# A change to a kernel

A Trainium2 kernel in raw Bass. Each change is traced through the code before it is run; then its result is given, and at the end why.

## The inputs

From the reference program:

~~~python
D_MODEL = 2048
BATCH = 1
SEQ = 256
DEPTH = 1
HEAD_DIM = 64
Q_BLOCK = 128
RMS_EPS = 1e-6
MASK_VALUE = -1e30
ALIBI_MAX_EXP = 8.0
FOX_HEADS = 7
NSA_HEADS = 8
NSA_KV_GROUPS = 2
NSA_CMP_LEN = 32
NSA_CMP_STRIDE = 16
NSA_SEL_BLOCK = 64
NSA_TOP_N = 16
NSA_WINDOW = 512
NSA_FORCE_SCORE = 1e4
DIL_CONFIGS = ((128, 1), (512, 4), (2048, 16))
DIL_HEADS_PER_GROUP = 3
DIL_HEADS = DIL_HEADS_PER_GROUP * len(DIL_CONFIGS)
DIFF_HEADS = 4
DIFF_QK_DIM = 64
DIFF_V_DIM = 2 * DIFF_QK_DIM
MIX_WIDTH = (FOX_HEADS + NSA_HEADS + DIL_HEADS) * HEAD_DIM + DIFF_HEADS * DIFF_V_DIM
D_FF = ((8 * D_MODEL + 3 * 256 - 1) // (3 * 256)) * 256
NSA_KV = NSA_KV_GROUPS * HEAD_DIM
N_IN = sum(w for _, w in IN_SPLITS)
CHUNK = 64
N_MEM = 256
NORM_EPS = 1e-6
NEG_INF = -1e30
A_HEADS = 8
A_HEAD_DIM = 128
A_WIDTH = A_HEADS * A_HEAD_DIM
A_LEFT_CHUNKS = 8
A_BAND = (A_LEFT_CHUNKS + 1) * CHUNK
REL_CLIP = 128
B_HEADS = 16
B_HEAD_DIM = 64
B_WIDTH = B_HEADS * B_HEAD_DIM
DECAY_LORA = 64
def setup_inputs(seed=0):
    out = dict(first_inputs(seed))
    for name, value in second_inputs(seed + 1).items():
        if name != "x":
            out[name + "_2"] = value
    return out
def setup_inputs(seed=0):
    import zlib
    import numpy as np
    out = dict(_drawn_inputs(seed))
    spreads = {}
    factors = {'norm_mix_g': 8.0,
     'norm_ffn_g': 7.757,
     'fox_f_bias': 3.138,
     'nsa_cmp_pos': 6.67,
     'diff_lambda': 3.861,
     'diff_subln_g': 8.0,
     'a_q_g_2': 8.0,
     'a_k_g_2': 8.0,
     'b_mu_w_2': 64.0,
     'b_k_k_2': 64.0,
     'b_k_a_2': 11.862,
     'b_ln_b_2': 22.434,
     'mem_norm_g_2': 8.0,
     'c_q_g_2': 8.0,
     'c_k_g_2': 8.0,
     'a_rel_bias_2': 8.0,
     'b_w2_2': 5.679,
     'b_ln_w_2': 4.788}
    for name, (base, spread) in spreads.items():
        noise = np.random.default_rng([zlib.crc32(name.encode()), seed]).standard_normal(out[name].shape)
        drawn = base * np.exp(spread * noise) if base else spread * noise
        out[name] = jnp.asarray(drawn.astype(out[name].dtype))
    for name, factor in factors.items():
        out[name] = (out[name] * factor).astype(out[name].dtype)
    return out
~~~

## The kernel

This version passes the check below. Parts that the changes do not touch are left out, as marked.

~~~python
import concourse.bass as bass
from concourse import mybir
from contextlib import ExitStack
import numpy as np
P = 128
SEQ = 256
TT = SEQ // P
D = 2048
KT = D // P
DH = 64
FOX, NSA, DIL, DIFF = 7, 8, 9, 4
N_CMP = 15
CMP_LEN, CMP_STRIDE = 32, 16
D_FF = 5632
KF = D_FF // P
CH = 512
LOAD = KT * CH
# ... lines 18 to 21 left out
F32R = mybir.dt.float32r
# ... lines 23 to 29 stand in the diff
    for name, n in (("mem", 4), ("w_in", 12), ("ada_b", N_ADA - N_EARLY), ("w_out", 4), ("ffn", 22), ("down", 12),
                    ("c_q", 2), ("a_qk", 4), ("a_v", 2), ("b_in", 6), ("z_in", 6), ("gates", 12),
                    ("ups", 6), ("w_o", 4)):
        PLAN[name] = (at, n)
# ... lines 34 to 38 left out
    at = 0
# ... lines 40 to 44 left out
N_ALIBI, N_DIL = 8, 9
N_TAB = N_ALIBI + N_DIL + 1
TAB_W = 3 * P
# ... lines 48 to 54 left out
         + [("diff", t, DIFF_Q + t, DIFF_K + t) for t in range(4)])
# ... lines 56 to 63 stand in the diff
N_BLOCK1 = PLAN["c_q"][0]
RING = 4
FILL = PLAN["a_qk"][0]
# ... lines 67 to 74 stand in the diff
          + [(PLAN["w_out"][0] + nb, q) for nb, q in W_OUT_ORDER]
          + [(PLAN[name][0] + i, q) for name, per in (("ffn", 4), ("down", 0))
             for i in range(PLAN[name][1]) for q in range(per or (4, 4, 3)[i % 3])])
# ... lines 78 to 80 left out
LORA = END1 + N_C_Q
UPS_ORDER = (0, 2, 1)
def source_of(g):
    if g < END1:
        return STREAM[g]
    load, q = divmod(g - END1 - (g > LORA), 4)
    load += N_BLOCK1
    i = load - PLAN["ups"][0]
    if 0 <= i < 6:
        load = PLAN["ups"][0] + 2 * UPS_ORDER[i // 2] + i % 2
    return load, q
def unit_of(load, q=0):
    if load >= N_BLOCK1:
        g = END1 + 4 * (load - N_BLOCK1) + q
        return g + (g >= LORA)
    return UNIT_AT[load, q]
# ... lines 97 to 102 left out
FILL_BANKS = (0, 1, 6)
def plan_fill():
# ... lines 105 to 108 left out
    end = unit_of(FILL + N_FILL)
# ... lines 110 to 125 left out
        first, first_low = (at_mm[v, 0], at_mm[v, 8]) if v < end else (len(order) - 1, len(order) - 1)
        for half in range(2):
# ... lines 128 to 130 left out
    for load in range(FILL, FILL + N_FILL):
        last = unit_of(load, 3)
        for m in range(TT):
            i = at_mm[last, 12 * m + 11]
            evict[order[min(i + m, len(order) - 1)]].append((load, m))
# ... lines 136 to 145 stand in the diff
    u, q = HOSTED, 0
    for n in range(N_STEPS):
        left = STEP_MM[n]
# ... lines 149 to 161 left out
        first, first_low = (at_mm[v, 0], at_mm[v, 8]) if v < LAST_HOSTED else (N_STEPS - 1, N_STEPS - 1)
        for half in range(2):
# ... lines 164 to 166 left out
    for k, (i, q, of) in enumerate(HOSTED_UNITS):
        if q == of - 1:
            for m in range(TT):
# ... lines 170 to 182 stand in the diff
        return N_ALIBI + N_DIL if n < FOX else N_ALIBI + n - FOX
# ... lines 184 to 192 left out
def constants():
# ... lines 194 to 201 left out
    tabs = np.zeros((N_TAB, SEQ, SEQ), np.float32)
    for i in range(N_ALIBI):
        tabs[i] = np.where(dist >= 0, -np.float32(2.0 ** (-(i + 1))) * dist, NEG)
# ... lines 205 to 212 left out
    end = np.arange(N_CMP) * CMP_STRIDE + CMP_LEN - 1
# ... lines 214 to 228 left out
    at, r = 0, {}
# ... lines 230 to 255 left out
def hybrid_blocks(nc, A, out):
    ctx = ExitStack()
    with ctx:
# ... lines 259 to 264 left out
        Wb = sb("weights", 2, LOAD)
        xT = sb("xT", KT, SEQ)
        h = sb("h", TT, D)
        xn = sb("xn", TT, D)
        arena = sb("arena", 22000)
        cst = sb("cst", N_CONST)
        misc = sb("misc", 870)
# ... lines 272 to 284 stand in the diff
            return cst[:, a:a + n]
# ... lines 286 to 292 left out
        early = arena[:, 12288:12288 + LOAD].rearrange("p (k n) -> p k n", n=CH)
        qk = arena[:, 0:8192].rearrange("p (t s) -> p t s", s=SEQ)
        tm = arena[:, 8192:12288].rearrange("p (m n) -> p m n", m=TT)
        tabs = arena[:, 12288:12288 + N_TAB * TAB_W].rearrange("p (t w) -> p t w", w=TAB_W)
        at = 12288 + N_TAB * TAB_W
# ... lines 298 to 301 left out
        ada_acc = arena[:, at:at + CH]
# ... lines 303 to 311 left out
        xT_flat = xT[:].rearrange("p k s -> p (k s)")
# ... lines 313 to 323 left out
        h_lo_b = parts("h_low_b", at_byte["xn"] + 4 * 3072, KF - LO_A, SEQ)
        def h_low(k):
            return h_lo_a[:, k:k + 4] if k < LO_A else h_lo_b[:, k - LO_A:k - LO_A + 4]
# ... lines 327 to 335 stand in the diff
        PIECE_AT = {4 + i * 82 // N_LATE: 8 * N_MID + i for i in range(N_LATE)}
        ADA_SUM_AT = {v + 1: N_EARLY + i // 8 for v, i in PIECE_AT.items() if i % 8 == 7}
        ADA_READ_AT = {v + 2: N_EARLY + i // 8 for v, i in PIECE_AT.items() if i % 8 == 7}
# ... lines 339 to 359 left out
        ada_tmp = sb("ada_tmp", CH)
# ... lines 361 to 364 left out
        fd_part = [arena[:, at:at + 1024].rearrange("p (m n) -> p m n", m=TT) for at in (0, 1024, 4096, 5120)]
        S = {n: sem(n) for n in (
# ... lines 367 to 373 stand in the diff
            "lam_in", "lam_exp", "o_ready", "subln_ready", "diff_in", "g_diag", "g_sum", "g_row_ready",
# ... lines 375 to 382 left out
        UNIT_IN = [S[f"unit_in{i}"] for i in range(RING)]
# ... lines 384 to 396 stand in the diff
            return N_CMP if PAIRS[p][0] == "cmp" else P * (qt + 1)
        AH, CHD, BH = 8, 4, 16
        W3 = 1024
        def tokens(at, n=W3):
# ... lines 401 to 466 left out
        ring_lo = parts("unit_low", wb_byte, RING, UNIT)
        unit_hi = parts("unit_high", wb_byte + 4 * RING * UNIT, 2, UNIT)
# ... lines 469 to 475 stand in the diff
        ya_hi, ya_lo = (parts(name, at_byte["arena"] + 4 * at, 4, 1024)
# ... lines 477 to 1364 left out
                V.tensor_tensor(added, added, psum[:, 4:6, 0:P].rearrange("p c (m n) -> p m c n", m=TT), ALU.add).then_inc(s_["qt"], 1)
# ... lines 1366 to 1497 left out
        for name, count in (("mem", 4), ("w_in", N_DENSE), ("w_out", 4), ("ffn", 22), ("down", 4), ("c_q", 2), ("ups", 12),
                            ("w_o", 4)):
# ... lines 1500 to 1502 left out
        def _(sp):
# ... lines 1504 to 1513 left out
            for g in range(N_UNITS):
                if g < RING:
                    sp.wait_ge(s_["mem_done"], 16 - RING + g + 1)
                else:
                    sp.wait_ge(s_["unit_done"], g - RING + 1)
                if g == LORA:
                    src = A["lora_w"].rearrange("p k n -> p (k n)")
                else:
                    load, q = source_of(g)
# ... lines 1523 to 1528 left out
                sp.dma_start(stored[:, :, c], h[:, :, c]).then_inc(s_["out_stored"], 16)
# ... lines 1530 to 1573 stand in the diff
            step = Steps(act, s_["act_step"])
            rounds = [0]
            def copy(out_, in_, scale=1.0):
                return nc.scalar.activation(out_, in_, ACT.Copy, scale=scale)
# ... lines 1578 to 1583 left out
            def read_transposes(n_tiles, scale=None, bias=None, dst=None, factor=1.0):
                dst = xT if dst is None else dst
                for r in range(n_tiles // 2):
                    bank = TRB + rounds[0] % 2
# ... lines 1588 to 1605 left out
            def split_transposes(n_tiles, dst, scale=None, bias=None, first=0):
                for r in range(first // 2, (first + n_tiles) // 2):
                    bank = TRB + rounds[0] % 2
                    rounds[0] += 1
                    act.wait_ge(s_["tr_ready"], rounds[0])
                    src = psum[:, bank].rearrange("p (k s) -> p k s", k=2)
                    if scale is None:
                        ins = copy(dst[:, 2 * r:2 * r + 2], src)
                    elif bias is not None:
                        for j in range(2):
                            k = 2 * r + j
                            ins = nc.scalar.activation(dst[:, k], src[:, j], ACT.Identity,
                                                       bias=bias[:, k:k + 1], scale=scale[:, k:k + 1])
                    else:
                        for j in range(2):
                            k = 2 * r + j
                            ins = copy(dst[:, k], src[:, j], scale=scale[:, k:k + 1])
                    ins.then_inc(s_["z_split"], 1)
# ... lines 1624 to 1647 left out
            nc.scalar.activation(c_act[:], v_("c"), ACT.Tanh, scale=0.5).then_inc(s_["c_exp"], 1)
# ... lines 1649 to 1660 left out
            square_sums(h, 1)
# ... lines 1662 to 1670 stand in the diff
            for q in range(2, 4):
                split_transposes(KT // 4, z_hi, scale_col, mod[:, 0:16], first=q * 4)
                high(q)
            def projected(pos):
                i = W_IN_ORDER[pos]
                act.wait_ge(s_["unit_done"], 4 * pos + 4)
                src = psum[:, 2 * (pos % 2):2 * (pos % 2) + 2]
                if i < 8:
                    copy(qk[:, 4 * i:4 * i + 4], src.rearrange("p b (c s) -> p (b c) s", s=SEQ),
                         scale=DH ** -0.5 if i < 4 else 1.0).then_inc(s_["acc_free"], 1)
                    return
                if i == 8:
                    act.wait_ge(s_["mem_saved"], 16)
                copy(tm[:, :, (i - 8) * CH:(i - 7) * CH], src).then_inc(s_["acc_free"], 1)
# ... lines 1685 to 1726 left out
            def read_probT(n):
# ... lines 1728 to 1733 left out
                copy(probT(n)[0:rows_, :, 0:w],
                     psum[0:rows_, TRB].rearrange("p (j k) -> p j k", j=2)[:, :, 0:w]).then_inc(s_["pt_ready"], 1)
# ... lines 1736 to 1738 left out
            def hosted_high(g, half):
                if half == 0:
                    act.wait_ge(UNIT_IN[g % RING], 16 * (g // RING + 1))
                    act.wait_ge(s_["unit_done"], g - 1)
                c = slice(half * UNIT // 2, (half + 1) * UNIT // 2)
                copy(unit_hi[:, g % 2, c], ring[:, g % RING, c]).then_inc(s_["unit_high" if half else "hosted_half"], 1)
            def hosted_read(i, m, g):
                if m == 0:
                    act.wait_ge(s_["hosted_done"], i + 1)
# ... lines 1748 to 1758 stand in the diff
                copy(z_hi[:, 2 * r:2 * r + 2], psum[:, bank].rearrange("p (k s) -> p k s", k=2)).then_inc(s_["z_split"], 1)
            for n in range(N_STEPS):
# ... lines 1761 to 1771 left out
                    nc.scalar.activation(dil_e[:], dil_e[:], ACT.Exp).then_inc(s_["dil_exp"], 1)
# ... lines 1773 to 1783 stand in the diff
            def read_g_row(n):
                act.wait_ge(s_["g_sum"], n + 1)
                copy(g_row2 if n else g_row, psum[:, 4:8].rearrange("p b n -> p (b n)")).then_inc(s_["g_row_ready"], 1)
# ... lines 1787 to 1796 left out
            act.wait_ge(s_["mod_ready"], 22)
# ... lines 1798 to 1817 left out
        def _(pe):
            rounds = [0]
            def transposes(src, n_tiles, first=0):
                for r in range(first // 2, (first + n_tiles) // 2):
                    bank = TRB + rounds[0] % 2
                    if rounds[0] >= 2:
                        pe.wait_ge(s_["tr_free"], rounds[0] - 1)
                    rounds[0] += 1
                    for j in range(2):
                        for m in range(TT):
                            k = 2 * r + j
                            ins = nc.tensor.transpose(psum[:, bank, (2 * j + m) * P:(2 * j + m + 1) * P],
                                                      src[:, m, k * P:(k + 1) * P], ident)
                    ins.then_inc(s_["tr_ready"], 1)
# ... lines 1832 to 1878 left out
            def ada_sum(i):
                if i < N_EARLY:
                    pe.wait_ge(s_["early_used"], 2 * i + 2)
                    if i:
                        pe.wait_ge(s_["mod_ready"], i + (i > 8))
                else:
                    pe.wait_ge(s_["piece_used"], 8 * (i - N_EARLY + 1))
                    pe.wait_ge(s_["mod_ready"], i + 1 + (i >= N_EARLY + N_MID))
                for j in range(4):
                    ins = nc.tensor.matmul(psum[:, ada_bank(i), j:j + 1],
                                           ada_buf(i)[:, j * P:(j + 1) * P], ones[:, 0:1], start=True, stop=True)
                ins.then_inc(s_["ada_sum"], 1)
# ... lines 1891 to 1893 left out
            pe.wait_ge(s_["tr_free"], rounds[0])
# ... lines 1895 to 1905 left out
            def x_ready(c):
                if c == 0:
                    pe.wait_ge(s_["norm_ready"], 4)
# ... lines 1909 to 1915 stand in the diff
                        transposes(xn, KT // 4)
# ... lines 1917 to 1919 left out
            def cmp_hidden():
                pe.wait_ge(s_["w1_in"], 32)
# ... lines 1922 to 1928 left out
                ins.then_inc(s_["cmp_hidden"], 1)
# ... lines 1930 to 1932 left out
            for pos in range(1, N_DENSE):
                pe.wait_ge(s_["acc_free"], acc + pos + 1)
                for q in range(4):
# ... lines 1936 to 1939 left out
                    slot = 4 * (pos - 1) + q
# ... lines 1941 to 1959 left out
            def scores(n):
# ... lines 1961 to 1965 left out
                else:
                    pe.wait_ge(s_["acc_free"], acc + N_DENSE + 2)
                if p == GROUPS[0][0]:
# ... lines 1969 to 1974 stand in the diff
                    key = kcT[r, :] if kind == "cmp" else qk[r, k, 0:nk]
                    ins = nc.tensor.matmul(psum[:, SB + j, 0:nk], qk[r, q, qs], key, start=True,
                                           stop=not (kind == "fd" and 2 * t + j < FOX))
                for j in range(2):
                    f = 2 * t + j
                    if kind == "fd" and f < FOX:
                        bank = psum[:, SB + j, 0:nk]
# ... lines 1982 to 1999 left out
            def values(n):
# ... lines 2001 to 2005 left out
                pe.wait_ge(s_["pt_ready"], n + 1)
                if p == GROUPS[g][0]:
                    if G >= 2:
                        pe.wait_ge(s_["pv_read"], G - 1)
# ... lines 2010 to 2016 stand in the diff
                    pe.wait_ge(s_["hosted_free"], 4)
# ... lines 2018 to 2029 left out
            def hosted(n):
                for g, a, b in HOSTED_PE[n]:
# ... lines 2032 to 2038 stand in the diff
                        m, part, k = u // 12, u // 4 % 3, u % 4
                        w, x = ((whi, z_hi), (whi, z_lo), (wlo, z_hi))[part]
                        if u == 8:
# ... lines 2042 to 2048 stand in the diff
                            elif j == 2:
# ... lines 2050 to 2063 stand in the diff
                    for m in range(TT):
                        k = 2 * r + j
                        ins = nc.tensor.transpose(psum[:, bank, (2 * j + m) * P:(2 * j + m + 1) * P],
                                                  o[:, m, k * P:(k + 1) * P], ident)
                ins.then_inc(s_["tr_ready"], 1)
            for n in range(N_STEPS):
                hosted(n)
# ... lines 2071 to 2093 stand in the diff
                    of = diag2 if n else diag
                    ins = nc.tensor.matmul(psum[:, 4 + b], ones, of[:, 4 * b:4 * b + 4].rearrange("p k n -> p (k n)"),
                                           start=True, stop=True)
                ins.then_inc(s_["g_sum"], 1)
            def w_out_unit(k, first, last):
                nb, q = W_OUT_ORDER[len(W_OUT_ORDER) - 8 + k]
                unit(LAST_HOSTED + k, 4 * q, 2 * (nb % 2), first, last, z_hi, z_lo)
            pe.wait_ge(s_["scored"], N_ATT)
# ... lines 2102 to 2111 stand in the diff
            g_rows(0)
# ... lines 2113 to 2145 left out
        def _(dve):
# ... lines 2147 to 2166 left out
            def split_transposes(n_tiles, hi, lo, scale=None, first=0):
                for r in range(first // 2, (first + n_tiles) // 2):
                    bank = TRB + z_rounds[0] % 2
                    z_rounds[0] += 1
                    dve.wait_ge(s_["z_split"], z_rounds[0])
                    src = psum[:, bank].rearrange("p (k s) -> p k s", k=2)
                    if scale is None:
                        ins = V.tensor_tensor(lo[:, 2 * r:2 * r + 2], src, hi[:, 2 * r:2 * r + 2].bitcast(F32), ALU.subtract)
                    else:
                        for j in range(2):
                            k = 2 * r + j
                            ins = V.scalar_tensor_tensor(lo[:, k], src[:, j], scale[:, k:k + 1], hi[:, k].bitcast(F32),
                                                         ALU.mult, ALU.subtract)
                    ins.then_inc(s_["tr_free"], 1)
            def split_affine(bias, first):
                for r in range(first // 2, first // 2 + 2):
                    bank = TRB + z_rounds[0] % 2
# ... lines 2184 to 2191 left out
                    V.tensor_tensor(z_lo[:, 2 * r:2 * r + 2], z_full[:, 2 * r:2 * r + 2], z_hi[:, 2 * r:2 * r + 2].bitcast(F32),
                                    ALU.subtract).then_inc(s_["tr_free"], 1)
# ... lines 2194 to 2198 left out
            def ada_part(k0, k1):
                n_early = ada_n[0]
# ... lines 2201 to 2207 stand in the diff
                            dve.wait_ge(s_["ada_sum"], n_early - 1)
                        ins = V.tensor_scalar(acc_, early[:, 0], c_act[:, 0:1], None, ALU.mult)
                    else:
                        if k == KT // 2:
                            dve.wait_ge(s_["early_used"], 2 * n_early + 1)
                        else:
                            dve.wait_ge(s_["ada_step"], ada_steps[0])
                        ins = V.scalar_tensor_tensor(acc_, early[:, k], c_act[:, k:k + 1], acc_, ALU.mult, ALU.add)
                    if (k + 1) % (KT // 2) == 0:
                        ins.then_inc(s_["early_used"], 1)
                    else:
                        ins.then_inc(s_["ada_step"], 1)
# ... lines 2220 to 2231 stand in the diff
                            dve.wait_ge(s_["ada_step"], ada_steps[0])
                        else:
                            dve.wait_ge(s_["piece_used"], i)
                        ins = V.scalar_tensor_tensor(acc_, ada_piece(i)[:, j], c_act[:, k:k + 1], acc_, ALU.mult, ALU.add)
                    if j:
                        ins.then_inc(s_["piece_used"], 1)
                    else:
                        ins.then_inc(s_["ada_step"], 1)
                        ada_steps[0] += 1
            def ada_read(i):
                dve.wait_ge(s_["ada_sum"], i + 1)
                a = VEC["ada_b"][0]
                V.tensor_tensor(mod[:, 4 * i:4 * i + 4], psum[:, ada_bank(i), 0:4], vec[:, a + 4 * i:a + 4 * i + 4],
                                ALU.add).then_inc(s_["mod_ready"], 1)
# ... lines 2246 to 2253 left out
            V.tensor_copy(lam[:, 3:4], lam[:, 0:1]).then_inc(s_["lam_in"], 1)
# ... lines 2255 to 2273 stand in the diff
            dve.wait_ge(s_["lam_exp"], 1)
# ... lines 2275 to 2278 left out
            def fox_logits():
# ... lines 2280 to 2283 left out
                V.scalar_tensor_tensor(fe[:], fz[:], -1.0, fz[:], ALU.mult, ALU.min).then_inc(s_["f_abs"], 1)
            def fox_logs():
                dve.wait_ge(s_["f_ln"], 2)
                step(V.tensor_scalar(fz[:], fz[:], 0.0, None, ALU.min)); step.wait()
                V.tensor_tensor(logf[:], fz[:], fe[:], ALU.subtract).then_inc(s_["logf_ready"], 1)
# ... lines 2289 to 2306 left out
            def gelu_out():
# ... lines 2308 to 2321 stand in the diff
                    slot = 4 * (pos - 1) + q
                    low(4 * pos + q)
                    if slot in ADA_READ_SLOT:
# ... lines 2325 to 2334 stand in the diff
                nk = keys(n)
# ... lines 2336 to 2338 left out
                elif n == 0:
                    dve.wait_ge(s_["tabs_in0"], 16)
                if (qt, p) == (0, GROUPS[2][0]):
                    dve.wait_ge(s_["tabs_in1"], 16)
# ... lines 2343 to 2356 left out
            def items(x, w):
                return x.rearrange("p (i d) -> p i d", d=w)
# ... lines 2359 to 2366 left out
            def finish(G):
# ... lines 2368 to 2371 left out
                if g <= 1:
                    V.tensor_copy(o[:, qt, 512 * g:512 * g + 512], bank_of(G)).then_inc(s_["pv_read"], 1)
                    if g == 0:
# ... lines 2375 to 2384 left out
                        dve.wait_ge(s_["pv_read"], G + 1)
# ... lines 2386 to 2390 left out
                if g <= 4:
                    branch = {2: 1, 3: 2, 4: 0}[g]
                    step(V.tensor_tensor(f, f, gate[:, qt, branch * 8:branch * 8 + 8], ALU.mult)); step.wait()
# ... lines 2394 to 2403 stand in the diff
                ff = f.rearrange("p (h a) -> p h a", a=2)
                step(V.tensor_scalar(ff[:, :, 1], ff[:, :, 1], lam[:, 2:3], None, ALU.mult)); step.wait()
                tmp = ada_tmp.rearrange("p (h a d) -> p h a d", h=2, a=2)
                V.tensor_tensor(items(ada_tmp, 2 * DH), items(bank_of(G), 2 * DH),
                                f.unsqueeze(2).broadcast_to([P, 4, 2 * DH]), ALU.mult).then_inc(s_["pv_read"], 1)
                dve.wait_ge(s_["pv_read"], G + 1)
                c0 = 1536 + (g - 5) * 256
                dst = o[:, qt, c0:c0 + 256].rearrange("p (h d) -> p h d", h=2)
                step(V.tensor_tensor(dst, tmp[:, :, 0], tmp[:, :, 1], ALU.add)); step.wait()
# ... lines 2413 to 2439 left out
            def bank_round(r, bank):
                z_rounds[0] += 1
                dve.wait_ge(s_["z_split"], z_rounds[0])
                V.tensor_tensor(z_lo[:, 2 * r:2 * r + 2], psum[:, bank].rearrange("p (k s) -> p k s", k=2),
                                z_hi[:, 2 * r:2 * r + 2].bitcast(F32), ALU.subtract).then_inc(s_["tr_free"], 1)
            def o_made():
                step.wait()
                V.tensor_copy(small0[:, 0:1], cst[:, 0:1]).then_inc(s_["o_ready"], 1)
            for n in range(N_ATT + 4):
# ... lines 2449 to 2457 left out
                if n - 4 in GROUP_END:
# ... lines 2459 to 2462 left out
                        diff_sums(qt)
# ... lines 2464 to 2472 stand in the diff
                    ada_read(MID_SUM[n])
            dve.wait_ge(s_["mod_ready"], 21)
            V.scalar_tensor_tensor(scale_col[:], mod[:, 64:80], 1.0, v_("norm_ffn"), ALU.add, ALU.mult)\
                .then_inc(s_["mod_ready"], 1)
# ... lines 2477 to 2480 left out
            def residual(name, n, nb):
                acc = FIRST_ACC[name]
                row, tmp = (g_row2, g_tmp2) if n else (g_row, fd_part[nb])
# ... lines 2484 to 2560 left out
    def put(name, w, first=0):
# ... lines 2562 to 2564 left out
    early = ada[:N_EARLY].reshape(N_EARLY, P, 2, LOAD // 2).transpose(0, 2, 1, 3)
# ... lines 2566 to 2573 left out
    for nb in range(4):
# ... lines 2575 to 2578 left out
    const, tabs = constants()
    vec = np.zeros((P, N_VEC), np.float32)
    def vput(name, a):
        at, n = VEC[name]
# ... lines 2583 to 2609 left out
    at = PLAN["ups"][0]
# ... lines 2611 to 2618 left out
    index = np.where(k // 64 <= q // 64, np.clip(q - k, -128, 128) + 128, 257)
# ... lines 2620 to 2639 left out
    A = {k: nc.dram_tensor(f"in_{k}", v.shape, F32, kind="ExternalInput").ap() for k, v in arrays.items()}
# ... lines 2641 to 2644 left out
~~~

## The check

Each version is built for the chip and then run in the instruction-level simulator with its race detector on. The run must end, and the outputs must be finite and agree with the reference within bounds. A version can fail by a data race, a semaphore race, a deadlock, NaN or inf, wrong values, a read of memory that it has not written, or a refusal by the build. The simulator fills memory that was never written with NaN and refuses most reads of bytes that still belong to an earlier tile.

## Change 1, to the kernel above

~~~diff
--- before.py
+++ after.py
@@ -23,7 +23,7 @@
 ALU = mybir.AluOpType
 ACT = mybir.ActivationFunctionType
 AX = mybir.AxisListType.X
-N_ADA, N_EARLY, N_FIRST_ADA, N_MID = 24, 17, 8, 3
+N_ADA, N_EARLY, N_MID = 24, 8, 12
 PLAN = {}
 def plan_loads():
     at = 0
@@ -56,8 +56,8 @@
 NPAIR = len(PAIRS)
 GROUPS = [range(0, 4), range(4, 8), range(8, 12), range(12, 16), range(16, 20), range(20, 22), range(22, 24)]
 GROUP_OF = {p: g for g, r in enumerate(GROUPS) for p in r}
-GROUP_SEQ = ([(qt, g) for qt in range(TT) for g in (1, 0)] + [(0, g) for g in (2, 3, 4, 5, 6)]
-             + [(1, g) for g in (2, 5, 6, 3, 4)])
+GROUP_SEQ = [(0, 1), (0, 0), (1, 1), (1, 0), (0, 4), (0, 2), (0, 3), (1, 2), (1, 3), (0, 5), (0, 6), (1, 5), (1, 6), (1, 4)]
+NSA_FIRST = (4, 2)
 UNIT_ORDER = [(qt, p) for qt, g in GROUP_SEQ for p in GROUPS[g]]
 N_ATT = len(UNIT_ORDER)
 UNIT = LOAD // 4
@@ -67,8 +67,8 @@
 N_FILL, N_PRE, PRE_MM = 30, 160, 12
 F_AV, F_B, F_Z, F_ZB, F_G = 4, 6, 12, 16, 18
 W_IN_USED = 288
-W_IN_ORDER = (7, 8, 0, 1, 2, 3, 4, 5, 6, 9, 10, 11)
-N_DENSE = 10
+W_IN_ORDER = (7, 8, 0, 1, 4, 5, 2, 9, 10, 11, 3, 6)
+N_DENSE = 8
 W_OUT_ORDER = ([(nb, q) for nb in range(4) for q in range(2)]
                + [(1, 3), (0, 3), (0, 2), (1, 2), (2, 2), (2, 3), (3, 2), (3, 3)])
 STREAM = ([(PLAN["w_in"][0] + i, q) for i in W_IN_ORDER for q in range(4)]
@@ -136,10 +136,11 @@
     return parts, ahead, high, low, evict
 FILL_PE, FILL_AHEAD, FILL_HIGH, FILL_LOW, FILL_EVICT = plan_fill()
 HOSTED = 4 * N_DENSE
-HOSTED_UNITS = [(i, q, 4) for i in range(2) for q in range(4)] + [(2 + nb, q, 2) for nb in range(4) for q in range(2)]
+HOSTED_LOADS = W_IN_ORDER[N_DENSE:]
+HOSTED_UNITS = [(i, q, 4) for i in range(4) for q in range(4)] + [(4 + nb, q, 2) for nb in range(4) for q in range(2)]
 LAST_HOSTED = HOSTED + len(HOSTED_UNITS)
-N_STEPS = N_ATT + 3
-STEP_MM = [12] * 8 + [6] * 16 + [7] * 24 + [8] * 3
+N_STEPS = N_ATT + 4
+STEP_MM = [12] * 32 + [9] * 16 + [8] * 3 + [24]
 def plan_hosted():
     parts = [[] for _ in range(N_STEPS)]
     at_mm = {}
@@ -170,13 +171,13 @@
                 evict[min(at_mm[HOSTED + k, 12 * m + 11] + m, N_STEPS - 1)].append((i, m, HOSTED + k))
     return parts, high, low, evict
 HOSTED_PE, HOSTED_HIGH, HOSTED_LOW, HOSTED_EVICT = plan_hosted()
-ADA_COUNT = [(k + 1) * 9 // 2 - k * 9 // 2 for k in range(32)]
-ADA_END = [next(k for k in range(32) if (k + 1) * 9 // 2 >= 16 * (m + 1)) for m in range(N_EARLY - N_FIRST_ADA)]
-ADA_SUM_SLOT = {k + 2: N_FIRST_ADA + m for m, k in enumerate(ADA_END)}
-ADA_READ_SLOT = {k + 4: N_FIRST_ADA + m for m, k in enumerate(ADA_END)}
-MID_PIECE = {(2 * i if i < 12 else 26 + (i - 12) * 18 // 11): i for i in range(8 * N_MID)}
+SLOT_PIECE = [range(k * 65 // 28, (k + 1) * 65 // 28) for k in range(28)]
+MID_PIECE = {**{n: 65 + n for n in range(15)}, **{32 + k: 80 + k for k in range(16)}}
+ADA_END = [next(k for k in range(28) if 8 * m + 7 in SLOT_PIECE[k]) for m in range(8)]
+ADA_SUM_SLOT = {min(k + 2, 27): N_EARLY + m for m, k in enumerate(ADA_END)}
+ADA_READ_SLOT = {min(k + 4, 27): N_EARLY + m for m, k in enumerate(ADA_END[:-1])}
 MID_SUM = {n + 2: N_EARLY + i // 8 for n, i in MID_PIECE.items() if i % 8 == 7}
-FD_ROUNDS, DIFF_ROUNDS = (20, 21, 22, 23), (48, 49)
+FD_ROUNDS = (28, 29, 30, 31)
 def table_of(kind, t, j):
     if kind == "fd":
         n = 2 * t + j
@@ -272,13 +273,13 @@
         psum = ctx.enter_context(nc.psum_tensor("psum", [P, 8, CH], F32))
         ACC, TRB, OB = 0, 4, 6
         def ada_buf(i):
-            if i % 2 == 0 and i < N_EARLY or N_EARLY <= i < N_EARLY + N_MID:
-                return ada_acc
-            return ada_tmp[:]
+            if i < 16 and i % 2 or i >= N_EARLY + N_MID:
+                return ada_tmp[:]
+            return ada_acc
         def ada_bank(i):
             if N_EARLY <= i < N_EARLY + N_MID:
-                return TRB
-            return OB if i < N_FIRST_ADA or i >= N_EARLY else TRB + 1
+                return TRB + 1 if i < 16 else TRB
+            return OB
         early2 = Wb[:, 1].rearrange("p (k n) -> p k n", n=CH)
         def const(name):
             a, n = CONST[name]
@@ -327,9 +328,12 @@
         xn_flat = xn[:].rearrange("p m n -> p (m n)")
         silu_g, gu = xn_flat[:, 0:1024], xn_flat[:, 1024:2048].rearrange("p (m n) -> p m n", m=TT)
         def ada_piece(i):
-            if i < 12:
-                return xn[:, 0, 1024:2048].rearrange("p (k n) -> p k n", n=CH)
-            at = xT_flat[:, 3072:4096] if i < 8 * N_MID else xn_flat[:, 2048:3072]
+            if i < 80:
+                at = arena[:, 12288 + i % 3 * 1024:12288 + (i % 3 + 1) * 1024]
+            elif i < 8 * N_MID:
+                at = (xT_flat[:, 3072:4096], Wb[:, 1, 3 * UNIT:3 * UNIT + 1024], Wb[:, 1, 3 * UNIT + 1024:4 * UNIT])[i % 3]
+            else:
+                at = xn_flat[:, 2048:3072]
             return at.rearrange("p (k n) -> p k n", n=CH)
         N_PIECES = 8 * (N_ADA - N_EARLY)
         N_LATE = N_PIECES - 8 * N_MID
@@ -367,7 +371,7 @@
             "x_in", "vec_in", "const_in", "mem_unit0", "mem_unit1", "mem_unit2", "mem_unit3", "mem_done", "mem_in1", "acc_free",
             "dve_step", "act_step", "ada_step", "ada_sum", "mod_ready",
             "c_exp", "stat_ready", "root_ready", "norm_ready", "tr_ready", "tr_free",
-            "tabs_in0", "tabs_in1", "w1_in", "early_in0", "early_in1", "early_in2", "early_in3", "early_used", "mem_saved", "piece_in", "piece_used", "gate_exp", "gate_done", "f_abs", "f_ln", "logf_ready",
+            "tabs_in0", "tabs_in1", "w1_in", "ada_in0", "ada_in1", "ada_in2", "ada_in3", "early_used", "mem_saved", "piece_used", "gate_exp", "gate_done", "f_abs", "f_ln", "logf_ready",
             "crow_sum", "crow_ready",
             "blk_ready", "cmp_hidden", "cmp_exp_in", "cmp_exp", "gelu_ready", "cmp_out", "kc_ready",
             "scores", "scored", "exps", "pt_sum", "pt_ready", "pv", "pv_read", "dil_in", "dil_exp",
@@ -384,13 +388,11 @@
         s_ = S
         block = ctx.enter_context(nc.Block())
         def early_of(n):
-            if n >= N_FIRST_ADA:
-                return early, 0, N_FIRST_ADA // 2 + n - N_FIRST_ADA
             return (early2 if n % 2 else early), 2 * (n % 2), n // 2
         small0 = small(2)
         GROUP_END = [UNIT_ORDER.index((qt, GROUPS[g][-1])) for qt, g in GROUP_SEQ]
         DIL_AT = [GROUP_END[GROUP_SEQ.index((qt, 0))] for qt in range(TT)]
-        DIFF_AT = [GROUP_END[GROUP_SEQ.index((qt, 6))] + 6 for qt in range(TT)]
+        DIFF_AT = [GROUP_END[GROUP_SEQ.index((qt, 6))] + 5 for qt in range(TT)]
         SB, OBS1 = 2, (5, 7)
         def keys(n):
             qt, p = UNIT_ORDER[n]
@@ -469,7 +471,7 @@
         z_lo = parts("z_low", wb_byte + 4 * (RING + 2) * UNIT, KT, SEQ)
         prob = arena[:, 19440:20464].rearrange("p (b j k) -> p b j k", b=2, j=2)
         def probT(n):
-            at = xn[:, 1, 1024:2048] if n < 36 else xT_flat[:, 2048:3072]
+            at = xn[:, 1, 1024:2048] if n < 32 else xT_flat[:, 2048:3072]
             return at.rearrange("p (b j k) -> p b j k", b=2, j=2)[:, n % 2]
         z_full = Wb[:, 1].rearrange("p (a k s) -> p a k s", a=2, s=SEQ)[:, 1]
         z_hi = parts("z_high", at_byte["xT"], KT, SEQ)
@@ -1530,44 +1532,37 @@
             sp.wait_ge(s_["out_stored"], 64)
         @block.gpsimd
         def _(pool):
-            def early_half(n, half):
-                k = slice(half * KT // 2, (half + 1) * KT // 2)
-                return pool.dma_start(early[:, k], A["ada_early"][n, half].rearrange("p (k n) -> p k n", n=CH))
             pool.dma_start(mem_x[:, 0], A["mem"][0:P]).then_inc(s_["mem_in"], 16)
-            for n in range(N_FIRST_ADA + 1):
+            for n in range(N_EARLY):
                 buf, which, _ = early_of(n)
                 for half in range(2):
                     if n >= 2:
                         pool.wait_ge(s_["early_used"], 2 * (n - 2) + half + 1)
                     k = slice(half * KT // 2, (half + 1) * KT // 2)
                     pool.dma_start(buf[:, k], A["ada_early"][n, half].rearrange("p (k n) -> p k n", n=CH))\
-                        .then_inc(s_[f"early_in{which + half}"], 16)
-            def early_loads(first, last):
-                with pool.Fori(first, last) as n:
-                    for half in range(2):
-                        pool.wait_ge(s_["early_used"], n * 2 + (half - 1))
-                        early_half(n, half).then_inc(s_[f"early_in{half}"], 16)
+                        .then_inc(s_[f"ada_in{which + half}"], 16)
             pool.wait_ge(s_["acc_free"], FIRST_ACC["mem"] + 4 + 2)
             pool.dma_start(mem_dram, arena[:, 8192:8192 + TT * D]).then_inc(s_["mem_saved"], 16)
             pool.wait_ge(s_["tr_ready"], 16)
             for half in range(2):
                 nc.gpsimd.dma_start(cmp_w1[half * DH:half * DH + DH], A["cmp_w1"]).then_inc(s_["w1_in"], 16)
-            early_loads(N_FIRST_ADA + 1, N_EARLY)
             n_tabs = A["tabs"].shape[1]
+            a = N_ALIBI * TAB_W
             pool.wait_ge(s_["early_used"], 2 * N_EARLY)
-            for half, (a, b) in enumerate(((N_ALIBI * TAB_W, n_tabs), (0, N_ALIBI * TAB_W))):
-                nc.gpsimd.dma_start(arena[:, 12288 + a:12288 + b], A["tabs"][:, a:b]).then_inc(s_[f"tabs_in{half}"], 16)
+            nc.gpsimd.dma_start(arena[:, 12288 + a:12288 + n_tabs], A["tabs"][:, a:n_tabs]).then_inc(s_["tabs_in0"], 16)
             for i in range(N_PIECES):
-                if i:
+                if i == 80:
+                    pool.wait_ge(s_["piece_used"], 80)
+                    nc.gpsimd.dma_start(arena[:, 12288:12288 + a], A["tabs"][:, 0:a]).then_inc(s_["tabs_in1"], 16)
+                    pool.wait_ge(s_["unit_done"], HOSTED + 4 * len(HOSTED_LOADS))
+                elif i >= 8 * N_MID:
                     pool.wait_ge(s_["piece_used"], i)
-                else:
-                    pool.wait_ge(s_["cmp_hidden"], 1)
-                if i == 12:
-                    pool.wait_ge(s_["unit_done"], unit_of(PLAN["w_in"][0] + 11, 3) + 1)
+                elif i >= 3:
+                    pool.wait_ge(s_["piece_used"], i - 2)
                 if i == 8 * N_MID:
                     pool.wait_ge(s_["tr_ready"], R_FFN)
                 src = A["loads"][PLAN["ada_b"][0] + i // 8][:, (i % 8) * 2 * CH:(i % 8 + 1) * 2 * CH]
-                pool.dma_start(ada_piece(i), src.rearrange("p (k n) -> p k n", n=CH)).then_inc(s_["piece_in"], 16)
+                pool.dma_start(ada_piece(i), src.rearrange("p (k n) -> p k n", n=CH)).then_inc(s_[f"ada_in{i % 3}"], 16)
             pool_block2(pool)
         @block.scalar
         def _(act):
@@ -1662,9 +1657,9 @@
             read_mem(1)
             read_mem(2)
             base, acc = PLAN["w_in"][0], FIRST_ACC["w_in"]
-            act.wait_ge(s_["early_used"], 2 * N_FIRST_ADA)
+            act.wait_ge(s_["early_used"], 2 * N_EARLY)
             high(0)
-            act.wait_ge(s_["mod_ready"], N_FIRST_ADA + 1)
+            act.wait_ge(s_["mod_ready"], N_EARLY + 1)
             split_transposes(KT // 2, z_hi, scale_col, mod[:, 0:16])
             high(1)
             read_mem(3)
@@ -1748,11 +1743,15 @@
                 else:
                     act.wait_ge(s_["unit_done"], g + 1)
                 src = psum[:, FILL_BANKS[(2 * i + m) % 3]]
-                if i < 2:
-                    w = W_IN_USED if i else CH
-                    copy(tm[:, m, (2 + i) * CH:(2 + i) * CH + w], src[:, 0:w]).then_inc(s_["hosted_free"], 1)
+                load = HOSTED_LOADS[i] if i < len(HOSTED_LOADS) else None
+                if load is None:
+                    copy(fd_part[i - len(HOSTED_LOADS)][:, m], src).then_inc(s_["hosted_free"], 1)
+                elif load >= 8:
+                    w = W_IN_USED if load == 11 else CH
+                    copy(tm[:, m, (load - 8) * CH:(load - 8) * CH + w], src[:, 0:w]).then_inc(s_["hosted_free"], 1)
                 else:
-                    copy(fd_part[i - 2][:, m], src).then_inc(s_["hosted_free"], 1)
+                    copy(qk[:, 4 * load + 2 * m:4 * load + 2 * m + 2], src.rearrange("p (c s) -> p c s", s=SEQ),
+                         scale=DH ** -0.5 if load < 4 else 1.0).then_inc(s_["hosted_free"], 1)
             def bank_round(r, bank):
                 rounds[0] += 1
                 act.wait_ge(s_["tr_ready"], rounds[0])
@@ -1773,11 +1772,10 @@
                 if n in DIFF_AT:
                     diff_root(DIFF_AT.index(n))
                 if n in FD_ROUNDS:
-                    act.wait_ge(s_["unit_done"], unit_of(PLAN["w_in"][0] + 11, 1) + 1)
-                    bank_round(FD_ROUNDS.index(n), FILL_BANKS[1])
-                if n in DIFF_ROUNDS:
-                    act.wait_ge(s_["unit_done"], unit_of(PLAN["w_in"][0] + 11, 3) + 1)
-                    bank_round(6 + DIFF_ROUNDS.index(n), TRB)
+                    act.wait_ge(s_["unit_done"], unit_of(PLAN["w_in"][0] + HOSTED_LOADS[-1], 1) + 1)
+                    bank_round(FD_ROUNDS.index(n), FILL_BANKS[2])
+                if n == N_ATT + 2:
+                    split_transposes(KT // 4, z_hi, first=12)
             split_transposes(KT // 4, z_hi, first=8)
             high(LAST_HOSTED + 2)
             high(LAST_HOSTED + 3)
@@ -1909,7 +1907,7 @@
                     pe.wait_ge(s_["tr_free"], KT // 2)
             for u in range(16):
                 if u == 15:
-                    ada_sum(N_FIRST_ADA - 1)
+                    ada_sum(N_EARLY - 1)
                 if u >= 14:
                     if u == 14:
                         x_ready(0)
@@ -1969,6 +1967,8 @@
                     pe.wait_ge(s_["crow_ready"], 2)
                 if kind == "cmp":
                     pe.wait_ge(s_["kc_ready"], 2)
+                if (qt, p) == (0, GROUPS[5][0]):
+                    pe.wait_ge(s_["hosted_free"], 8)
                 qs = slice(qt * P, qt * P + P)
                 for j in range(2):
                     r = slice(j * DH, j * DH + DH)
@@ -2010,7 +2010,7 @@
                     elif G == 1:
                         pe.wait_ge(s_["kc_ready"], 2)
                     else:
-                        pe.wait_ge(s_["mod_ready"], N_EARLY + 1)
+                        pe.wait_ge(s_["mod_ready"], 17)
                 if (qt, p) == (0, 3):
                     pe.wait_ge(s_["hosted_free"], 2)
                 if (qt, p) == (0, GROUPS[5][0]):
@@ -2032,7 +2032,8 @@
                     i, q, of = HOSTED_UNITS[g - HOSTED]
                     whi = unit_hi[:, g % 2].rearrange("p (k n) -> p k n", n=CH)
                     wlo = ring_lo[:, g % RING].rearrange("p (k n) -> p k n", n=CH)
-                    width = W_IN_USED if i == 1 else CH
+                    load = HOSTED_LOADS[i] if i < len(HOSTED_LOADS) else None
+                    width = W_IN_USED if load == 11 else CH
                     if a == 0:
                         pe.wait_ge(s_["unit_high"], g + 1)
                     for u in range(a, b):
@@ -2042,7 +2043,7 @@
                             pe.wait_ge(s_["unit_low"], g + 1)
                         j = 2 * i + m
                         if q == 0 and u in (0, 12):
-                            if j == 4:
+                            if j == 2 * len(HOSTED_LOADS):
                                 pe.wait_ge(s_["tr_free"], rounds[0])
                             if j >= 3:
                                 pe.wait_ge(s_["hosted_free"], j - 2)
@@ -2050,14 +2051,22 @@
                                 pe.wait_ge(s_["kc_ready"], 1)
                             else:
                                 pe.wait_ge(s_["acc_free"], acc + N_DENSE + 1)
-                        ins = mm(psum[:, FILL_BANKS[j % 3], 0:width], x[:, 4 * q + k, m * P:(m + 1) * P], w[:, k, 0:width],
-                                 start=(q == 0 and u in (0, 12)), stop=(q == of - 1 and u in (11, 23)), skip_group_check=True)
+                        bank = psum[:, FILL_BANKS[j % 3]]
+                        first, last = q == 0 and u in (0, 12), q == of - 1 and u in (11, 23)
+                        if load is not None and load < 8:
+                            for c in range(2):
+                                cs = slice((2 * m + c) * P, (2 * m + c + 1) * P)
+                                ins = mm(bank[:, c * SEQ:(c + 1) * SEQ], w[:, k, cs], x[:, 4 * q + k],
+                                         start=(first and c == 0), stop=last, skip_group_check=True)
+                        else:
+                            ins = mm(bank[:, 0:width], x[:, 4 * q + k, m * P:(m + 1) * P], w[:, k, 0:width],
+                                     start=first, stop=last, skip_group_check=True)
                         if q == of - 1 and u == 11:
                             ins.then_inc(s_["hosted_done"], 1)
                     if b == PER_UNIT:
                         ins.then_inc(s_["unit_done"], 1)
-            def bank_round(r, bank, ready):
-                pe.wait_ge(s_["o_ready"], ready)
+            def bank_round(r, bank):
+                pe.wait_ge(s_["o_ready"], 1)
                 pe.wait_ge(s_["tr_free"], rounds[0])
                 rounds[0] += 1
                 for j in range(2):
@@ -2071,23 +2080,24 @@
                 if n < N_ATT:
                     scores(n)
                 if 2 <= n < N_ATT + 2:
-                    if n - 1 in DIFF_ROUNDS:
-                        pe.wait_ge(s_["tr_free"], rounds[0])
                     if n - 1 in MID_SUM:
                         pe.wait_ge(s_["mod_ready"], MID_SUM[n - 1] + 2)
                     transpose_probs(n - 2)
-                if n >= 3:
+                if 3 <= n < N_ATT + 3:
                     values(n - 3)
                 if n in FD_ROUNDS:
                     if n == FD_ROUNDS[0]:
-                        pe.wait_ge(s_["hosted_free"], 2)
-                    bank_round(FD_ROUNDS.index(n), FILL_BANKS[1], 1)
-                if n in DIFF_ROUNDS or n in MID_SUM:
+                        pe.wait_ge(s_["hosted_free"], 6)
+                    bank_round(FD_ROUNDS.index(n), FILL_BANKS[2])
+                if n in MID_SUM:
                     pe.wait_ge(s_["pt_ready"], n - 1)
-                if n in DIFF_ROUNDS:
-                    bank_round(6 + DIFF_ROUNDS.index(n), TRB, 2)
-                if n in MID_SUM:
                     ada_sum(MID_SUM[n])
+                if n == N_ATT + 2:
+                    pe.wait_ge(s_["o_ready"], 2)
+                    pe.wait_ge(s_["pt_ready"], N_ATT)
+                    pe.wait_ge(s_["mod_ready"], N_EARLY + N_MID + 1)
+                    pe.wait_ge(s_["pv_read"], len(GROUP_SEQ) - 1)
+                    transposes(o, KT // 4, 12)
             def g_rows(n):
                 pe.wait_ge(s_["g_diag"], n + 1)
                 for b in range(4):
@@ -2102,10 +2112,8 @@
             pe.wait_ge(s_["tr_free"], rounds[0])
             w_out_unit(0, True, False)
             pe.wait_ge(s_["o_ready"], 3)
-            pe.wait_ge(s_["pv_read"], len(GROUP_SEQ))
-            pe.wait_ge(s_["pt_ready"], N_ATT)
             transposes(o, KT // 4, 8)
-            pe.wait_ge(s_["hosted_free"], 2 * 6)
+            pe.wait_ge(s_["hosted_free"], 2 * (len(HOSTED_LOADS) + 4))
             w_out_unit(1, True, False)
             pe.wait_ge(s_["tr_free"], rounds[0])
             w_out_unit(2, False, True)
@@ -2201,7 +2209,7 @@
                 early, which, nth = early_of(n_early)
                 for k in range(k0, k1):
                     if k % (KT // 2) == 0:
-                        dve.wait_ge(s_[f"early_in{which + k // (KT // 2)}"], 16 * (nth + 1))
+                        dve.wait_ge(s_[f"ada_in{which + k // (KT // 2)}"], 16 * (nth + 1))
                     acc_ = ada_buf(n_early)
                     if k == 0:
                         if n_early >= 2:
@@ -2220,12 +2228,13 @@
                         ada_steps[0] += 1
                 ada_n[0] += k1 == KT
             def ada_pieces(i):
-                dve.wait_ge(s_["piece_in"], 16 * (i + 1))
+                n = N_EARLY + i // 8
+                dve.wait_ge(s_[f"ada_in{i % 3}"], 16 * (N_EARLY // 2 + i // 3 + 1))
                 for j in range(2):
                     k = 2 * (i % 8) + j
-                    acc_ = ada_buf(N_EARLY + i // 8)
+                    acc_ = ada_buf(n)
                     if k == 0:
-                        dve.wait_ge(s_["ada_sum"], N_EARLY + i // 8)
+                        dve.wait_ge(s_["ada_sum"], n if n > 16 else n - 1)
                         ins = V.tensor_scalar(acc_, ada_piece(i)[:, 0], c_act[:, 0:1], None, ALU.mult)
                     else:
                         if j:
@@ -2255,19 +2264,19 @@
             V.tensor_scalar(v_("subln"), v_("subln"), 1.0 - LAM_INIT, None, ALU.mult).then_inc(s_["subln_ready"], 1)
             rms(0)
             scale_tokens(mem_x)
-            for i in range(N_FIRST_ADA):
+            for i in range(N_EARLY):
                 ada_part(0, KT)
                 if i:
                     ada_read(i - 1)
                 if i == 4:
                     rms(1)
                     scale_tokens(h)
-            ada_read(N_FIRST_ADA - 1)
-            dve.wait_ge(s_["mod_ready"], N_FIRST_ADA)
+            ada_read(N_EARLY - 1)
+            dve.wait_ge(s_["mod_ready"], N_EARLY)
             V.scalar_tensor_tensor(scale_col[:], mod[:, 16:32], 1.0, v_("norm_mix"), ALU.add, ALU.mult)\
                 .then_inc(s_["mod_ready"], 1)
             dve.wait_ge(s_["mod_ready"], 9)
-            dve.wait_ge(s_["early_used"], 2 * N_FIRST_ADA)
+            dve.wait_ge(s_["early_used"], 2 * N_EARLY)
             for q in range(4):
                 split_affine(mod[:, 0:16], 4 * q)
                 low(q)
@@ -2308,14 +2317,6 @@
                 dve.wait_ge(s_["cmp_exp"], 1)
                 step(V.tensor_scalar(z[4], z[3], 0.5, 0.5, ALU.mult, ALU.add)); step.wait()
                 V.tensor_tensor(z[5], z[4], z[0], ALU.mult).then_inc(s_["gelu_ready"], 1)
-            def ada_run(count):
-                while count:
-                    k = ada_at[0]
-                    end = min(KT, k + count)
-                    ada_part(k, end)
-                    count -= end - k
-                    ada_at[0] = end % KT
-            ada_at = [0]
             beside = {(1, 3): blocks, (2, 3): fox_logits, (3, 1): gelu_in, (3, 3): fox_logs, (4, 0): gelu_out}
             for pos in range(1, N_DENSE):
                 for q in range(4):
@@ -2325,10 +2326,11 @@
                         ada_read(ADA_READ_SLOT[slot])
                     if (pos, q) in beside:
                         beside[pos, q]()
-                    if slot < len(ADA_COUNT):
-                        ada_run(ADA_COUNT[slot])
+                    for i in SLOT_PIECE[slot]:
+                        ada_pieces(i)
             low(HOSTED)
             low(HOSTED + 1)
+            ada_read(2 * N_EARLY - 1)
             def score(n):
                 qt, p = UNIT_ORDER[n]
                 kind, t, _, _ = PAIRS[p]
@@ -2394,10 +2396,11 @@
                     dst = items(o[:, qt, 1024:1536], DH)
                     if g == 4:
                         step(V.tensor_scalar(f, f, const("valid")[:, qt:qt + 1], None, ALU.mult)); step.wait()
-                    tmp = items(ada_tmp if g > 2 else o[:, qt, 1024:1536], DH)
+                    add = g != NSA_FIRST[qt]
+                    tmp = items(ada_tmp if add else o[:, qt, 1024:1536], DH)
                     V.tensor_tensor(tmp, items(bank_of(G), DH), f.unsqueeze(2).broadcast_to([P, 8, DH]), ALU.mult)\
                         .then_inc(s_["pv_read"], 1)
-                    if g > 2:
+                    if add:
                         dve.wait_ge(s_["pv_read"], G + 1)
                         step(V.tensor_tensor(dst, dst, tmp, ALU.add)); step.wait()
                     return
@@ -2464,9 +2467,9 @@
                     if qt == 1 and g in (0, 4):
                         o_made()
                 if n in FD_ROUNDS:
-                    bank_round(FD_ROUNDS.index(n), FILL_BANKS[1])
-                if n in DIFF_ROUNDS:
-                    bank_round(6 + DIFF_ROUNDS.index(n), TRB)
+                    bank_round(FD_ROUNDS.index(n), FILL_BANKS[2])
+                if n == N_ATT + 2:
+                    split_transposes(KT // 4, z_hi, z_lo, first=12)
                 if n in MID_PIECE:
                     ada_pieces(MID_PIECE[n])
                 if n in MID_SUM:
~~~

### Trace

1. Hunks in order.
- Constants: N_EARLY 17→8, N_MID 3→12.
- Orders: GROUP_SEQ reordered, NSA_FIRST added, W_IN_ORDER changed, N_DENSE 10→8.
- Hosting: four projection loads hosted (10, 11, 3, 6), N_STEPS 52, new STEP_MM.
- SLOT_PIECE, MID_PIECE and the ADA slots are redefined; FD_ROUNDS moves to 28–31 on bank 6; DIFF_ROUNDS goes.
- `ada_buf`, `ada_bank` and `ada_piece` get new homes; semaphores `ada_in0..3` replace `early_in*` and `piece_in`.
- `early_of`, DIFF_AT (+5) and the probT switch (32).
- Pool: loops and waits rewritten.
- ACT: hosted eviction into `qk`, the diff transpose rounds at n=50.
- PE: the same, plus new waits in `scores` and the tail, and a changed wait in `values`.
- DVE: pieces in the dense slots, the `add` flag.

2. Counts. STEP_MM sums to 384+144+24+24=576, and 24 units of 24 give 576; its length is 32+16+3+1=52=N_ATT+4. SLOT_PIECE covers 0..64, and MID_PIECE covers 65..79 at n=0..14 and 80..95 at n=32..47. 8*N_MID is 96, so no piece is missing.

3. Ada slots. ADA_END is 3, 6, 10, 13, 17, 20, 24, 27. The sums fall in slots 5, 8, 12, 15, 19, 22, 26, 27, without collision; the reads are 7, 10, 14, 17, 21, 24, 27, then `ada_read(2*N_EARLY - 1)` = 15. Could slot 27 lock? DVE does `ada_read(14)`, which needs PE's sum 14 (slot 26), then pieces 62..64. Sum 15 on PE needs piece_used 64 and mod_ready 16, which read 14 provides. Piece 64 (n=16) waits ada_sum 15 only (`n - 1`), so there is no cycle.

4. Accumulators. Group 16 uses `ada_acc`, last used by 14; ada_sum≥15 covers it. Group 17 waits for 17, that is sum 16, in the same buffer. Group 9 in `ada_tmp` waits 8, covering sum 7. Reuse is guarded each time.

5. Pieces and semaphores. Early loads give each `ada_in` four increments of 16, to 64. Piece 0 waits 16*(4+0+1)=80, piece 3 waits 96. Can pieces i and i+3 be in flight together? `pool.wait_ge(s_["piece_used"], i - 2)` says no: piece i-3 has been consumed. Pool's early_used 16 wait separates the early loads from the pieces. Buffers 12288..15360 are exactly the alibi columns (8*384=3072), while tabs_in0 fills from 15360 up. The alibi DMA waits piece_used 80.

6. Does group (0,4), now at n=16..19, read alibi tables before tabs_in1, waited at n=20? The rest of `table_of` and the score body are left out. `constants` builds separate compressed positions (`end = ...`), and `cmp` has N_CMP=15 keys, which does not fit the SEQ-wide tables. Nothing printed shows a cmp read of the alibi columns.

7. Pieces 80..95 use xT_flat[3072:4096] (z_hi tiles 12–15) and the last unit of Wb (z_lo tiles 8–15). Pool waits `unit_done` HOSTED+16=48, so unit 47, the last projection reader, is done at step 31. DVE first needs piece 80 at n=32, after its FD round 31, so no cycle appears. The rounds at n=50 write tiles 12–15 after PE's mod_ready 21. Reads 0..7 and the scale make 9, so `ada_read(19)` makes 21, and it follows every piece.

8. FD rounds. Loads take eight steps each: i=2 in steps 16–23 with j=4,5 on banks 1 and 6; i=3 in steps 24–31 with j=6,7 on banks 0 and 1. Bank 6 is therefore free after hosted_free 6, which PE awaits at step 28. j=8 takes bank 6 at step 32 and waits tr_free for all rounds. z_hi tiles 0–7 are overwritten from step 28: ACT waits unit_done 46, so unit 45 (q=1) has read them, and steps 28–31 read only tiles 8–15. DVE's z_lo write follows z_split.

9. probT(32) moves to xT_flat[2048:3072], z_hi tiles 8–11. Unit 46 reads those in steps 28–29. The transposes for 32 are issued at PE step 34, and the Trainium skill's TensorE page says MATMULs complete in program order, so the ACT copy behind them cannot overtake that read.

10. Hosted q/k accumulation. In one bank, c=0 has `start=(first and c == 0)` and c=1 has no start. By the PSUM page of the Trainium skill, the first start clears the bank's bits and c=1, on clear columns, overwrites; later parts add. Disjoint columns, 2*256=512 fp32, exactly one bank. Eviction puts c into tiles 4*load+2m+c, matching `cs = (2m+c)*P`. Loads 3 and 6 fill tiles 12–15 and 24–27.

11. Who reads them? Their first users are the diff pairs; `scores` waits hosted_free 8 at (0,5), n=36, and the last of those evictions is due near step 32. Load 10 is still i=0 (hosted_free 2) and load 11 is i=1 (4), so the old value waits still mean the same loads. fd Q and K (0, 1, 4, 5), NSA Q (2) and load 7 are dense. The `fd_part` evictions land on qk tiles 0–7 and 16–23, whose scores ended by n=15.

12. Mid sums in bank 4 are at n=8, 16, 41, 49. PE waits pt_ready n-1, which at 49 is 48, all copied; the next transposes wait mod_ready MID_SUM+2. Bank 5, used for groups 8–15, is guarded by mod_ready 17 (`ada_read(15)`) before the first values.

13. Tail. At n=50 `transposes` uses banks 4 and 5. pv_read 13 covers G=12; G=13 should lie in bank 7 of OBS1=(5,7). o_ready 2 should be the diff result: (1,6) ends at 43, sums come at DVE n=47, the root at ACT n=48, and (1,4) finishes at n=51 as third. The DVE line that applies the root is left out; it must come before the split at n=50. The removed pv_read 14 wait is implied by o_ready 3, raised after that finish. Two rounds replace two, so the parity and R_FFN keep their values.

14. NSA sum. qt 0 runs 4,2,3 and qt 1 runs 2,3,4; NSA_FIRST=(4,2) makes exactly the first write assign and the others add.

15. Weighing. The riskiest new access is the piece DMA over z_hi/z_lo tiles, closed by `unit_done` HOSTED+16 and at the far end by mod_ready 21. The residual doubt lies in unseen lines, the cmp tables and the diff timing. No fault follows from the printed code; the forecast is a pass.

Verdict before the run: it passes the check (chance of passing: 75 in 100).

### Result

The version passed the check. It also gave the right result on a Trainium2 chip.

## Why change 1 passed

A near version deadlocked:

~~~text
DeadlockException: Deadlock detected!
simulate(): machine quiescent with 37 timeline(s) still parked — deadlock:
  core 0 I-1012: parked on SemWait { wait: SyncWait { sync_type: semaphore, id: 130, ant_name: Some("piece_used"), wait_mode: sem_ge_imm, wait_value: Some(70), wait_reg: None }, receive_overhead_ns: 8 }
  core 0 I-1458: parked on SemWait { wait: SyncWait { sync_type: semaphore, id: 148, ant_name: Some("pt_sum"), wait_mode: sem_ge_imm, wait_value: Some(3), wait_reg: None }, receive_overhead_ns: 4 }
[cut]
~~~

From that version to this one:

~~~diff
--- before.py
+++ after.py
@@ -175,6 +175,6 @@
 MID_PIECE = {**{n: 65 + n for n in range(15)}, **{32 + k: 80 + k for k in range(16)}}
 ADA_END = [next(k for k in range(28) if 8 * m + 7 in SLOT_PIECE[k]) for m in range(8)]
-ADA_SUM_SLOT = {k + 2: N_EARLY + m for m, k in enumerate(ADA_END)}
-ADA_READ_SLOT = {k + 4: N_EARLY + m for m, k in enumerate(ADA_END)}
+ADA_SUM_SLOT = {min(k + 2, 27): N_EARLY + m for m, k in enumerate(ADA_END)}
+ADA_READ_SLOT = {min(k + 4, 27): N_EARLY + m for m, k in enumerate(ADA_END[:-1])}
 MID_SUM = {n + 2: N_EARLY + i // 8 for n, i in MID_PIECE.items() if i % 8 == 7}
 FD_ROUNDS = (28, 29, 30, 31)
@@ -2331,4 +2331,5 @@
             low(HOSTED)
             low(HOSTED + 1)
+            ada_read(2 * N_EARLY - 1)
             def score(n):
                 qt, p = UNIT_ORDER[n]
~~~

The easiest place to break is the last pair of modulation sums beside the dense slots. `N_DENSE = 8` leaves slots 0 to 27, and `ADA_END` is 3, 6, 10, 13, 17, 20, 24, 27. The near version's `k + 2` puts sum 15 in slot 29; `k + 4` puts reads 14 and 15 in slots 28 and 31. The loops never visit those slots, so the instructions are never emitted.

`mod_ready` then stops at 15: reads 0 to 7, the scale, reads 8 to 13. The first `values` call (G = 0, step 3) waits for 17, from `pe.wait_ge(s_["mod_ready"], 17)`. PE stops there, after transposing probabilities 0 and 1, which likely explains the waiter on `pt_sum` 3. DVE consumes pieces 65 to 68 at n = 0 to 3, giving `piece_used` 69. The wait for 70 is Pool's `i - 2` at i = 72. The message names neither the PE wait nor the engine of I-1458; the rest is cut.

`min(k + 2, 27)`, `min(k + 4, 27)` and the added `ada_read(2 * N_EARLY - 1)` emit all three and bring the count to 17. The deciding rule comes from the code: every awaited increment must be emitted, and not behind a wait that needs it.

The trace in hindsight. Step 3 decided it by running the clamped slots, and step 12 tied `mod_ready` 17 to `ada_read(15)`. Recounted: sums in 5, 8, 12, 15, 19, 22, 26, 27; reads in 7, 10, 14, 17, 21, 24, 27, then read 15. Step 15 ranked a DMA as riskiest, while the near run failed on the counts of steps 3 and 12.

Step 6 (tables read by the compressed scores) and step 13 (the diff root's timing, and bank 7 for the last group) rested on left-out lines. The pass settles these for the simulator's check; the chip result reported is a right output.

To carry over. When a change shortens a loop that places work by slot number, check that every computed slot, offset included, still lies inside the loop, and recount each semaphore total that a later wait expects.
